# A change to a kernel

A Trainium2 kernel in Tile. Each change is traced through the code before it is run; then its result is given, and at the end why.

## The inputs

From the reference program:

~~~python
D_MODEL = 1024
BATCH = 1
SEQ = 256
DEPTH = 2
D_MIX = D_MODEL
N_ATTN_HEADS = 8
HEAD_DIM = 64
D_ATTN = N_ATTN_HEADS * HEAD_DIM
D_LRU = D_MIX - D_ATTN
N_LRU_BLOCKS = 8
LRU_BLOCK = D_LRU // N_LRU_BLOCKS
CONV_WIDTH = 4
LRU_C = 8.0
DILATED_PATTERNS = ((128, 1), (512, 4), (2048, 16))
N_BUCKETS = 32
MAX_DISTANCE = 2048
D_IN = 3 * D_ATTN + 2 * D_LRU
D_FF_DENSE = 2816
N_EXPERTS = 8
TOP_K = 2
D_FF_EXPERT = 3584
N_DENSE = (DEPTH + 1) // 2
N_MOE = DEPTH // 2
DEEPNORM_ALPHA = (2.0 * DEPTH) ** 0.25
DEEPNORM_BETA = (8.0 * DEPTH) ** -0.25
LN_EPS = 1e-5
RMS_EPS = 1e-6
NEG_INF = -1e30
kernel_name = 'hybrid_rglru_dilated_attn_moe'
f32 = jnp.float32
_drawn_inputs = setup_inputs
def setup_inputs(seed: int = 0) -> dict:
    key = jax.random.key(seed)
    ks = jax.random.split(key, 24)
    nrm = lambda k, shape, scale: jax.random.normal(k, shape, f32) * scale
    a0 = jax.random.uniform(ks[9], (DEPTH, D_LRU), f32, minval=0.9, maxval=0.999)
    s0 = a0 ** (1.0 / LRU_C)
    return {
        'x': nrm(ks[0], (BATCH, SEQ, D_MODEL), 1.0),
        'w_in': nrm(ks[1], (DEPTH, D_MODEL, D_IN), D_MODEL ** -0.5),
        'conv_w': nrm(ks[2], (DEPTH, CONV_WIDTH, 1, D_LRU), CONV_WIDTH ** -0.5),
        'conv_b': nrm(ks[3], (DEPTH, D_LRU), 0.01),
        'w_a': nrm(ks[4], (DEPTH, N_LRU_BLOCKS, LRU_BLOCK, LRU_BLOCK), LRU_BLOCK ** -0.5),
        'b_a': nrm(ks[5], (DEPTH, D_LRU), 0.01),
        'w_x': nrm(ks[6], (DEPTH, N_LRU_BLOCKS, LRU_BLOCK, LRU_BLOCK), LRU_BLOCK ** -0.5),
        'b_x': nrm(ks[7], (DEPTH, D_LRU), 0.01),
        'lru_lambda': jnp.log(s0) - jnp.log1p(-s0),
        'rel_bias': nrm(ks[8], (N_BUCKETS, N_ATTN_HEADS), 0.5),
        'g_attn': 1.0 + nrm(ks[10], (DEPTH, D_ATTN), 0.02),
        'g_lru': 1.0 + nrm(ks[11], (DEPTH, D_LRU), 0.02),
        'w_out': nrm(ks[12], (DEPTH, D_MIX, D_MODEL), D_MIX ** -0.5 * DEEPNORM_BETA),
        'ln1_g': 1.0 + nrm(ks[13], (DEPTH, D_MODEL), 0.02),
        'ln1_b': nrm(ks[14], (DEPTH, D_MODEL), 0.01),
        'ln2_g': 1.0 + nrm(ks[15], (DEPTH, D_MODEL), 0.02),
        'ln2_b': nrm(ks[16], (DEPTH, D_MODEL), 0.01),
        'ffn_w_gate': nrm(ks[17], (N_DENSE, D_MODEL, D_FF_DENSE), D_MODEL ** -0.5),
        'ffn_w_up': nrm(ks[18], (N_DENSE, D_MODEL, D_FF_DENSE), D_MODEL ** -0.5),
        'ffn_w_down': nrm(ks[19], (N_DENSE, D_FF_DENSE, D_MODEL), D_FF_DENSE ** -0.5 * DEEPNORM_BETA),
        'router_w': nrm(ks[20], (N_MOE, D_MODEL, N_EXPERTS), D_MODEL ** -0.5),
        'moe_w_gate': nrm(ks[21], (N_MOE, N_EXPERTS, D_MODEL, D_FF_EXPERT), D_MODEL ** -0.5),
        'moe_w_up': nrm(ks[22], (N_MOE, N_EXPERTS, D_MODEL, D_FF_EXPERT), D_MODEL ** -0.5),
        'moe_w_down': nrm(ks[23], (N_MOE, N_EXPERTS, D_FF_EXPERT, D_MODEL), D_FF_EXPERT ** -0.5 * DEEPNORM_BETA),
    }
def setup_inputs(seed=0):
    import zlib
    import numpy as np
    out = dict(_drawn_inputs(seed))
    spreads = {}
    factors = {'b_a': 22.949, 'b_x': 8.0, 'g_attn': 6.386, 'g_lru': 11.953}
    for name, (base, spread) in spreads.items():
        noise = np.random.default_rng([zlib.crc32(name.encode()), seed]).standard_normal(out[name].shape)
        drawn = base * np.exp(spread * noise) if base else spread * noise
        out[name] = __import__('jax').numpy.asarray(drawn.astype(out[name].dtype))
    for name, factor in factors.items():
        out[name] = (out[name] * factor).astype(out[name].dtype)
    return out
~~~

## The kernel

This version passes the check below. Parts that the changes do not touch are left out, as marked.

~~~python
import math
from contextlib import ExitStack
import concourse.bass as bass
import concourse.tile as tile
from concourse import mybir
from concourse.bass import ds
from concourse._compat import with_exitstack
F32 = mybir.dt.float32
F32R = mybir.dt.float32r
I32 = mybir.dt.int32
AF = mybir.ActivationFunctionType
ALU = mybir.AluOpType
AX = mybir.AxisListType
P = 128
D = 1024
S = 256
H = 8
DA = 512
DIN = 2560
FD = 2816
FE = 3584
E = 8
DEPTH = 2
ALPHA = (2.0 * DEPTH) ** 0.25
LN_EPS = 1e-5
RMS_EPS = 1e-6
GELU_C = math.sqrt(2.0 / math.pi)
KC = D // P
UNSEL = 1024.0
NHI = 4
NM4 = 11
NM2 = 8
NW_BASE = 3
NW_MX = 3
NW_EXTRA = 6
LOOK = 2
class WeightStream:
    def __init__(self, tc, pool, units):
        self.nc = tc.nc
        self.units = units
        self.loaded = 0
        self.n_hi = 0
        self.n_lo = 0
        self.taken = 0
        self.w = {}
        self.hl = {}
        self.owner = {}
        self.free = [(pool, f"w{j}") for j in range(NW_BASE)]
        self.ring = {p: [(pool, f"{p}{j}") for j in range(NHI)] for p in ("hi", "lo")}
        self.first = None
    def add_ring(self, pool, n):
        self.free += [(pool, f"w{j}") for j in range(n)]
        self._fill()
    def shrink_lo(self):
        self.free.append(self.ring["lo"].pop(0))
        self._fill()
    def _tile(self, slot, i, kind, dt):
        return slot[0].tile([P, 2048], dt, name=f"{kind}{i}", tag=slot[1])
    def _split_tile(self, i, kind):
        slot = self.ring[kind].pop(0)
        self.ring[kind].append(slot)
        return self._tile(slot, i, kind, F32R)
    def _fill(self):
        while self.free and self.loaded < len(self.units):
            self._load()
    def _load(self):
        i = self.loaded
        src, dims, scale = self.units[i]
        self.owner[i] = self.free.pop(0)
        w = self._tile(self.owner[i], i, "w", F32)
# ... lines 71 to 81 left out
    def _parts(self, i):
        scale = self.units[i][2]
        m = 2 if i == 0 or scale is not None else 1
        n = 2048 // m
        return [(slice(j * n, (j + 1) * n), scale[j] if scale is not None else None) for j in range(m)]
# ... lines 87 to 101 left out
    def _lo(self, engine=None):
# ... lines 103 to 105 left out
        V = engine or self.nc.vector
# ... lines 107 to 109 left out
        for a, sc in self._parts(i):
# ... lines 111 to 115 left out
            if i == 0:
                self.first[1](1)
        self.hl[i].append(lo)
        self.n_lo += 1
        self.free.append(self.owner.pop(i))
        self._fill()
    def ahead_hi(self, n=LOOK):
        while self.n_hi < min(len(self.units), self.taken + n):
            self._hi()
    def ahead(self, n=LOOK):
        while self.n_lo < min(len(self.units), self.taken + n):
            self._lo()
    def next(self, look=LOOK):
        i = self.taken
        while self.n_lo <= i:
            self._lo()
        self.taken += 1
        self.ahead(look)
        hi, lo = self.hl.pop(i)
        k = self.units[i][1][0]
        return (hi.rearrange("p (k n) -> p k n", k=k), lo.rearrange("p (k n) -> p k n", k=k))
@with_exitstack
def trunk(ctx, tc, x, xT, w_in, w_out, prm, wbd, rb, ohc, cst, ln1_g, ln1_b, ln2_g, ln2_b,
          ffn_w_gate, ffn_w_up, ffn_w_down, router_w, moe_w_gate, moe_w_up, moe_w_down, out):
    nc = tc.nc
    V, A, T, G = nc.vector, nc.scalar, nc.tensor, nc.gpsimd
    base = ctx.enter_context(tc.tile_pool(name="base", bufs=1))
    ps = ctx.enter_context(tc.tile_pool(name="ps", bufs=1, space=bass.MemoryType.PSUM))
    dram = ctx.enter_context(tc.tile_pool(name="dram", bufs=1, space=bass.MemoryType.DRAM))
    ctx.enter_context(tc.manual_schedule())
    cnt = [0]
    def sm(shape=None):
        cnt[0] += 1
        t = ps.tile([P, 512], F32, name=f"sm{cnt[0]}", tag="sm", bufs=4)
        if shape:
            t = t.rearrange("p (a b) -> p a b", a=shape)
        return t
    bank_pool = [None, None]
    def banks():
        if bank_pool[0] is not None:
            bank_pool[0].close()
        cnt[0] += 1
        bank_pool[0] = ExitStack()
        bank_pool[1] = bank_pool[0].enter_context(
            tc.tile_pool(name=f"banks{cnt[0]}", bufs=1, space=bass.MemoryType.PSUM, reuse_waits="tile"))
    def halves():
        cnt[0] += 1
        return [bank_pool[1].tile([P, 512], F32, name=f"acc{cnt[0]}_{i}", tag="acc", bufs=4) for i in range(2)]
    def big(shape=None):
        cnt[0] += 1
        t = bank_pool[1].tile([P, 1024], F32, name=f"big{cnt[0]}", tag="big", bufs=2)
        if shape:
            t = t.rearrange("p (a b) -> p a b", a=shape)
        return t
    def mm(o, l, r, first, last):
        T.matmul(o, l, r, start=first, stop=last)
    prms = base.tile([P, 144], F32, name="prms")
    units = []
    TS = [slice(0, P), slice(P, S)]
    HS = [slice(0, 512), slice(512, 1024)]
    def kblk(w, c0, n):
        return w[:, c0:c0 + n].rearrange("(k p) e -> p k e", p=P)
    def rblk(w, r0, n):
        return w[r0:r0 + n * P, :].rearrange("(k p) e -> p k e", p=P)
    def prm_col(L, i, c):
        j = L * 72 + i * 4 + c
        return prms[:, j:j + 1]
    def ln_col(L, which, gb, k):
        j = L * 72 + 40 + which * 16 + gb * 8 + k
        return prms[:, j:j + 1]
    def mixer_units(L):
        w = w_in[L]
        for c0 in (1536, 1792, 0, 256, 512, 768, 2048, 2304):
            units.append((kblk(w, c0, 256), (8, 256), None))
        for kh in range(2):
            units.append((w[kh * 512:(kh + 1) * 512, 1024:1536].rearrange("(k p) e -> p k e", p=P), (4, 512), None))
        for c in (4, 6, 0, 2):
            sc = [prm_col(L, 8 + (c + j) // 4, (c + j) % 4) for j in range(2)]
            units.append((rblk(w_out[L], c * P, 2), (2, 1024), sc))
    mixer_units(0)
    for fp in range(FD // 256):
        units.append((kblk(ffn_w_gate[0], fp * 256, 256), (8, 256), None))
        units.append((kblk(ffn_w_up[0], fp * 256, 256), (8, 256), None))
        if fp > 0:
            units.append((rblk(ffn_w_down[0], (fp - 1) * 256, 2), (2, 1024), None))
    units.append((rblk(ffn_w_down[0], FD - 256, 2), (2, 1024), None))
    mixer_units(1)
    NB = FE // 512
    blocks = [(e, b) for e in range(E) for b in range(NB)]
    def gu_src(w, e, b, kh):
        return w[0, e, kh * 512:(kh + 1) * 512, b * 512:(b + 1) * 512].rearrange("(k p) f -> p k f", p=P)
    for i, (e, b) in enumerate(blocks):
        for w in (moe_w_gate, moe_w_up):
            for kh in range(2):
                units.append((gu_src(w, e, b, kh), (4, 512), None))
        if i > 0:
            e1, b1 = blocks[i - 1]
            for j in range(2):
                units.append((rblk(moe_w_down[0, e1], b1 * 512 + j * 256, 2), (2, 1024), None))
    for j in range(2):
        units.append((rblk(moe_w_down[0, E - 1], (NB - 1) * 512 + j * 256, 2), (2, 1024), None))
    wpool = ctx.enter_context(tc.tile_pool(name="wpool", bufs=1))
    U = WeightStream(tc, wpool, units)
    mxs = ExitStack()
    mxp = mxs.enter_context(tc.tile_pool(name="mxp", bufs=1, side="right"))
    xh = mxp.tile([P, KC, S], F32R, name="xh")
    xl = mxp.tile([P, KC, S], F32R, name="xl")
    ax = base.tile([P, 2, D], F32, name="ax")
    csts = base.tile([P, 640], F32, name="csts")
    ident = csts[:, 0:128]
    iota0 = csts[:, 128:256]
    iota1 = csts[:, 256:384]
    tri = csts[:, 384:512]
    jmask = csts[:, 512:640].rearrange("p (t a b) -> p t a b", t=2, a=8)
    trir = base.tile([P, P], F32R, name="trir")
    onesr = base.tile([P, P], F32R, name="onesr")
    ones = base.tile([P, 2], F32, name="ones")
    mhalf = base.tile([P, 1], F32, name="mhalf")
    V.memset(ones, 1.0)
    V.memset(mhalf, -0.5)
    V.tensor_scalar(onesr, ones[:, 0:1].to_broadcast([P, P]), 1.0, None, op0=ALU.mult)
    bias_t = mxp.tile([P, H, S], F32, name="bias_t")
    rw = base.tile([P, KC, E], F32, name="rw")
    lnp = ctx.enter_context(tc.tile_pool(name="lnp", bufs=1))
    def row_bcast(v):
        return bass.AP(tensor=v.tensor, offset=v.offset, ap=[[0, P], [1, D]])
    def ln_params(g, b, L):
        tg = lnq.tile([P, D], F32, name=f"lng{cnt[0]}", tag="lng")
        tb = lnq.tile([P, D], F32, name=f"lnb{cnt[0]}", tag="lnb")
        cnt[0] += 1
        nc.sync.dma_start(tg, row_bcast(g[L]))
        nc.sync.dma_start(tb, row_bcast(b[L]))
        return tg, tb
    def rsqrt(o, ms, eps, scale):
        V.tensor_scalar(o, ms, scale, eps, op0=ALU.mult, op1=ALU.add)
        G.tensor_tensor(out=o, in0=o, in1=mhalf, op=ALU.pow)
    class LayerNorm:
        def __init__(self, r, gb, o):
            self.r, self.gb, self.o = r, gb, o
            self.st = lnp.tile([P, 2, 6], F32, name=f"st{cnt[0]}", tag="st", bufs=2)
            self.mv = lnp.tile([P, 2], F32, name=f"mv{cnt[0]}", tag="mv", bufs=2)
            cnt[0] += 1
        def stats(self, hf):
            V.bn_stats(self.st[:, hf, :], self.r[:, HS[hf]])
        def apply(self):
            r, mv = self.r, self.mv
            V.bn_aggr(mv, self.st)
            rsqrt(mv[:, 1:2], mv[:, 1:2], LN_EPS, 1.0)
            for n in HS:
                V.scalar_tensor_tensor(r[:, n], r[:, n], mv[:, 0:1], self.gb[0][:, n],
                                       op0=ALU.subtract, op1=ALU.mult)
            for n in HS:
                V.scalar_tensor_tensor(self.o[:, n], r[:, n], mv[:, 1:2], self.gb[1][:, n],
                                       op0=ALU.mult, op1=ALU.add)
    def transpose_x(y, q, emit):
        p = sm(4)
        for j in range(4):
            k = q * 4 + j
            T.transpose(p[:, j, :], y[:, k * P:(k + 1) * P], ident)
        emit(slice(q * 4, q * 4 + 4), p)
    def run(mms, between={}):
        for i, m in enumerate(mms):
            if i in between:
                between[i]()
            mm(*m)
    rt = ctx.enter_context(tc.tile_pool(name="rt", bufs=1))
    xt = [rt.tile([P, D], F32, name=f"xt{t}") for t in range(2)]
    nsp8 = base.tile([P, 2, 4], F32, name="nsp8")
    setup = ExitStack()
    sp_ = setup.enter_context(tc.tile_pool(name="setup", bufs=1))
    xTs = sp_.tile([P, KC, S], F32, name="xTs")
    rbs = base.tile([33, H], F32, name="rbs")
    ohs = base.tile([33, 384], F32, name="ohs")
    vb = base.tile([H, 384], F32, name="vb")
    ev = base.tile([P, 2, 4], F32, name="ev")
    zv = base.tile([P, 2, 4], F32, name="zv")
    z2 = base.tile([P, 2, 4], F32, name="z2")
    sr = base.tile([P, 2, 4], F32, name="sr")
    def x_load(j):
        if j < 2:
            a = slice(j * 4, j * 4 + 4)
            nc.sync.dma_start(xTs[:, a, :], xT[:, a, :])
    xs = [0, 0]
    def x_split(part):
        j = xs[part]
        xs[part] += 1
        if j < 2:
            a = slice(j * 4, j * 4 + 4)
            if part == 0:
                A.activation(xh[:, a, :], xTs[:, a, :], AF.Copy)
            else:
                V.tensor_tensor(out=xl[:, a, :], in0=xTs[:, a, :], in1=xh[:, a, :].bitcast(F32), op=ALU.subtract)
    U.first = (x_load, x_split)
    x_load(0)
    x_split(0)
    x_split(1)
    U.ahead(1)
    nc.scalar.dma_start(prms, prm)
    nc.scalar.dma_start(rbs, rb)
    nc.scalar.dma_start(ohs, ohc)
    nc.scalar.dma_start(csts, cst)
    nc.scalar.dma_start(rw, router_w[0].rearrange("(k p) e -> p k e", p=P))
    U.ahead()
    def softplus():
        lam = prms.rearrange("p (l n) -> p l n", l=2)[:, :, 28:32]
        V.tensor_scalar(ev, lam, -1.0, None, op0=ALU.mult)
        V.tensor_tensor(out=ev, in0=ev, in1=lam, op=ALU.max)
        A.activation(ev, ev, AF.Exp, scale=-1.0)
        V.tensor_scalar(zv, ev, 2.0, None, op0=ALU.add)
        V.reciprocal(z2, zv)
        V.tensor_tensor(out=zv, in0=ev, in1=z2, op=ALU.mult)
        V.tensor_tensor(out=z2, in0=zv, in1=zv, op=ALU.mult)
        V.memset(sr, 1.0 / 17.0)
        for n in (15.0, 13.0, 11.0, 9.0, 7.0, 5.0, 3.0, 1.0):
            V.tensor_tensor(out=sr, in0=sr, in1=z2, op=ALU.mult)
            V.tensor_scalar(sr, sr, 1.0 / n, None, op0=ALU.add)
        V.tensor_tensor(out=sr, in0=sr, in1=zv, op=ALU.mult)
        V.tensor_scalar(ev, lam, -1.0, 0.0, op0=ALU.mult, op1=ALU.max)
        V.tensor_scalar(sr, sr, 2.0, None, op0=ALU.mult)
        V.tensor_tensor(out=sr, in0=sr, in1=ev, op=ALU.add)
        V.tensor_scalar(nsp8, sr, -8.0, None, op0=ALU.mult)
    def bias_setup():
        A.activation(trir, tri, AF.Copy)
        vps = sm()
        mm(vps[0:H, 0:384], rbs, ohs, True, True)
        V.tensor_copy(vb, vps[0:H, 0:384])
        vd = dram.tile([H, 384], F32, name="vd")
        vr = dram.tile([P, H, 384], F32, name="vr")
        nc.gpsimd.dma_start(vd, vb)
        nc.gpsimd.dma_start(vr.rearrange("p h n -> p (h n)"),
                            bass.AP(tensor=vd.tensor, offset=vd.offset, ap=[[0, P], [1, H * 384]]))
# ... lines 347 to 349 left out
    def proj_unit(p, w, o):
        wh, wl = w
        for c in range(2):
            cs = slice(c * P, (c + 1) * P)
            for k in range(KC):
                mm(p[:, c, o], wh[:, k, cs], xh[:, k, o], k == 0, False)
                mm(p[:, c, o], wh[:, k, cs], xl[:, k, o], False, False)
                mm(p[:, c, o], wl[:, k, cs], xh[:, k, o], False, k == KC - 1)
    def project():
        p = sm(2)
        proj_unit(p, U.next(), slice(0, S))
        return p
    def first_projects(prev):
# ... lines 363 to 365 left out
        for t in range(2):
            p = sm(2)
            mms = []
            for j in range(2):
                wh, wl = w[j]
                for k in range(KC):
                    mms.append((p[:, j, :], xh[:, k, TS[t]], wh[:, k, :], k == 0, False))
                    mms.append((p[:, j, :], xh[:, k, TS[t]], wl[:, k, :], False, False))
                for k in range(KC):
                    mms.append((p[:, j, :], xl[:, k, TS[t]], wh[:, k, :], False, k == KC - 1))
            run(mms, {42: x_in[0], 47: x_in[1]} if t == 0 else {})
            if t == 0:
                x_in[2]()
            res.append(p)
        return res
    def transpose_pair(src):
        p = sm(2)
        for c in range(2):
            for t in range(2):
                T.transpose(p[:, c, TS[t]], src(t, c), ident)
        return p
    def down_mm(acc, first, last, lh, ll, wh, wl):
        for hf in range(2):
            mm(acc[hf], lh, wh[:, HS[hf]], first, False)
            mm(acc[hf], lh, wl[:, HS[hf]], False, False)
        for hf in range(2):
            mm(acc[hf], ll, wh[:, HS[hf]], False, last)
    def mixer(L, pool, prev):
        def mt(shape, name, dt=F32):
            n = math.prod(shape[1:])
            tag = {1024: "m4", 512: "m2"}.get(n, name)
            return pool.tile(shape, dt, name=f"{name}_{L}", tag=tag, bufs={"m4": NM4, "m2": NM2}.get(tag, 1))
# ... lines 398 to 402 left out
        def conv(j, p):
            for c in range(2):
                cc = 2 * j + c
                A.activation(uc[:, cc, :], p[:, c, :], AF.Identity, scale=prm_col(L, 3, cc), bias=prm_col(L, 4, cc))
                for w, sh in ((2, 1), (1, 2), (0, 3)):
                    V.scalar_tensor_tensor(uc[:, cc, sh:], p[:, c, :S - sh], prm_col(L, w, cc), uc[:, cc, sh:],
                                           op0=ALU.mult, op1=ALU.add)
        def project_to(dst, j, scale):
            p = project()
            A.activation(dst[:, 2 * j:2 * j + 2, :], p, AF.Copy, scale=scale)
# ... lines 413 to 444 left out
        V.tensor_tensor(out=rg, in0=av, in1=av, op=ALU.mult)
        V.scalar_tensor_tensor(th, rg, 1.0, th, op0=ALU.add, op1=ALU.mult)
        V.tensor_tensor(out=ig, in0=ig, in1=uc, op=ALU.mult)
        project_to(kT, 1, 1.0)
        A.activation(th, th, AF.Sqrt, scale=-0.25)
        V.tensor_tensor(out=ig, in0=ig, in1=th, op=ALU.mult)
# ... lines 451 to 454 left out
        def project_gate(j):
            p = project()
            o = slice(2 * j, 2 * j + 2)
            A.activation(gt[:, o, :], p, AF.Copy)
            A.activation(tg[:, o, :], p, AF.Square)
# ... lines 460 to 463 left out
        Z = mt([P, 2, H], "Z")
# ... lines 465 to 474 left out
        def exps(par):
            for t, Pt in enumerate((P0[par], P1[par])):
                for c in range(4):
                    h = 2 * c + par
                    A.activation(Pt[:, c, :], Pt[:, c, :], AF.Exp, bias=mx[:, t, par, c:c + 1],
                                 accum_out=Z[:, t, h:h + 1])
# ... lines 481 to 493 left out
        V.tensor_scalar(tg, tg, 0.044715, 1.0, op0=ALU.mult, op1=ALU.add)
        V.tensor_tensor(out=tg, in0=tg, in1=gt, op=ALU.mult)
        A.activation(tg, tg, AF.Tanh, scale=GELU_C)
        V.scalar_tensor_tensor(gt, tg, 1.0, gt, op0=ALU.add, op1=ALU.mult)
        V.tensor_tensor(out=gt, in0=gt, in1=uc, op=ALU.mult)
        for kh in range(2):
# ... lines 500 to 508 left out
        if L == DEPTH - 1:
            mxs.close()
            U.add_ring(moe_stack.enter_context(tc.tile_pool(name="wr", bufs=1, side="right",
# ... lines 512 to 519 left out
        V.tensor_tensor(out=Ll, in0=gt, in1=Lh.bitcast(F32), op=ALU.subtract)
# ... lines 521 to 535 left out
        def out_l(u):
            wh, wl = U.next(2)
            for t in range(2):
                if u == 0:
                    pl[t] = big(2)
                p = pl[t]
                for j in range(2):
                    c = 2 * u + j
                    down_mm((p[:, 0, :], p[:, 1, :]), c == 0, c == 3, Lh[:, c, TS[t]], Ll[:, c, TS[t]],
                            wh[:, j, :], wl[:, j, :])
        def out_r(t):
            V.scalar_tensor_tensor(r[t], pl[t].rearrange("p a b -> p (a b)"), rl[:, t:t + 1], r[t],
                                   op0=ALU.mult, op1=ALU.add)
# ... lines 549 to 561 left out
        O = mt([P, 2, H, 64], "O")
# ... lines 563 to 591 left out
        def mms(t, hf):
            p = pas[t][hf] = sm()
            n = HS[hf]
            m = []
            for c in range(4):
                wh, wl = wA[c // 2]
                m.append((p, Ah[:, c, TS[t]], wh[:, c % 2, n], c == 0, False))
                m.append((p, Ah[:, c, TS[t]], wl[:, c % 2, n], False, False))
            for c in range(4):
                m.append((p, Al[:, c, TS[t]], wA[c // 2][0][:, c % 2, n], False, c == 3))
            return m
        def add(t, hf):
            n = HS[hf]
            V.scalar_tensor_tensor(r[t][:, n], pas[t][hf], ra[:, t:t + 1], r[t][:, n], op0=ALU.mult, op1=ALU.add)
        return mms, add, gb
    def dense(pool, prev):
        nfp = FD // 256
        def split(src):
            hhl = pool.tile([P, 2, 2, S], F32R, name=f"hhl{cnt[0]}", tag="m4", bufs=NM4)
            cnt[0] += 1
            A.activation(hhl[:, 0], src, AF.Copy)
            V.tensor_tensor(out=hhl[:, 1], in0=src, in1=hhl[:, 0].bitcast(F32), op=ALU.subtract)
            return hhl
        def glu(pg, pu):
            sg = pool.tile([P, 2, S], F32, name=f"sg{cnt[0]}", tag="m2", bufs=NM2)
            A.activation(sg, pg, AF.Silu)
            V.tensor_tensor(out=sg, in0=sg, in1=pu, op=ALU.mult)
            return split(sg)
        def down(fp, t, w, hhl):
            for j in range(2):
                down_mm(acc[t], fp == 0 and j == 0, fp == nfp - 1 and j == 1,
                        hhl[:, 0, j, TS[t]], hhl[:, 1, j, TS[t]], w[0][:, j, :], w[1][:, j, :])
        px = first_projects(prev)
# ... lines 625 to 627 left out
        sg = pool.tile([P, 2, S], F32, name="sgx", tag="m2", bufs=NM2)
        for t in range(2):
            A.activation(sg[:, t, :], px[t][:, 0, :], AF.Silu)
            V.tensor_tensor(out=sg[:, t, :], in0=sg[:, t, :], in1=px[t][:, 1, :], op=ALU.mult)
        for fp in range(1, nfp):
            pg = project()
            if fp == 1:
                hprev = split(transpose_pair(lambda t, c: sg[:, t, c * P:(c + 1) * P]))
            pu = project()
            if fp == nfp - 1:
                U.ahead(3)
            hcur = glu(pg, pu)
            if fp < nfp - 1:
                w = U.next()
                for t in range(2):
                    down(fp - 1, t, w, hprev)
            hprev, hold = hcur, hprev
        U._lo(G)
        w = [U.next(1), U.next(0)]
        hh = [hold, hprev]
        def mms(t, hf):
            n = HS[hf]
            m = []
            for c in range(4):
                h, (wh, wl) = hh[c // 2], w[c // 2]
                m.append((acc[t][hf], h[:, 0, c % 2, TS[t]], wh[:, c % 2, n], False, False))
                m.append((acc[t][hf], h[:, 0, c % 2, TS[t]], wl[:, c % 2, n], False, False))
                m.append((acc[t][hf], h[:, 1, c % 2, TS[t]], wh[:, c % 2, n], False, c == 3))
            return m
        def add(t, hf):
            n = HS[hf]
            V.tensor_tensor(out=ax[:, t, n], in0=ax[:, t, n], in1=acc[t][hf], op=ALU.add)
        return mms, add, gb
    setup.close()
    moe_stack = ExitStack()
    mx_stack = ExitStack()
    lnq = mx_stack.enter_context(tc.tile_pool(name="lnq", bufs=1))
    mpool = mx_stack.enter_context(tc.tile_pool(name="mpool", bufs=1))
    def x_emit(t):
        def emit(a, p):
            h = xh[:, a, TS[t]]
            A.activation(h, p, AF.Copy)
            V.tensor_tensor(out=xl[:, a, TS[t]], in0=p, in1=h.bitcast(F32), op=ALU.subtract)
        return emit
    def scaled(t):
        A.activation(ax[:, t, :], xt[t], AF.Copy, scale=ALPHA)
    def boundary(f):
        mms, add, gb = f
        ln = [LayerNorm(ax[:, t, :], gb, xt[t]) for t in range(2)]
        for hf in range(2):
            run(mms(0, hf))
            add(0, hf)
            ln[0].stats(hf)
        ln[0].apply()
        run(mms(1, 0))
        add(1, 0)
        ln[1].stats(0)
        run(mms(1, 1), {8: lambda: transpose_x(xt[0], 0, x_emit(0)), 11: lambda: transpose_x(xt[0], 1, x_emit(0))})
        U.ahead_hi(3)
        scaled(0)
        add(1, 1)
        ln[1].stats(1)
        ln[1].apply()
        def rest():
            U.ahead(2)
            scaled(1)
        return [lambda: transpose_x(xt[1], 0, x_emit(1)), lambda: transpose_x(xt[1], 1, x_emit(1)), rest]
    f = mixer(0, mpool, None)
    f = dense(mpool, f)
    f = mixer(1, mpool, f)
    xf = [mpool.tile([P, 4, S], F32, name=f"xf{q}", tag="m4", bufs=NM4) for q in range(2)]
    def xf_emit(t):
        def emit(a, p):
            A.activation(xf[a.start // 4][:, :, TS[t]], p, AF.Copy)
        return emit
    mms, add, gb = f
    ln = [LayerNorm(ax[:, t, :], gb, xt[t]) for t in range(2)]
    for t in range(2):
        for hf in range(2):
            run(mms(t, hf))
            add(t, hf)
            ln[t].stats(hf)
        ln[t].apply()
    plg = sm()
    for t in range(2):
        for q in range(2):
            transpose_x(xt[t], q, xf_emit(t))
        for k in range(KC):
            mm(plg[:, t * E:(t + 1) * E], xf[k // 4][:, k % 4, TS[t]], rw[:, k, :], k == 0, k == KC - 1)
        scaled(t)
        if t == 0:
            U._hi()
    U.ahead_hi(4)
    mx_stack.close()
    banks()
    ep = moe_stack.enter_context(tc.tile_pool(name="ep", bufs=1, reuse_waits="tile"))
    wx = moe_stack.enter_context(tc.tile_pool(name="wx", bufs=1, side="right", reuse_waits="tile"))
    U.add_ring(wx, NW_EXTRA)
    for i in range(2):
        U._lo(G)
    lg = rt.tile([P, 2, E], F32, name="lg")
    cmp = ep.tile([P, 2, E, 2, E], F32, name="cmp", tag="oht")
    rank = rt.tile([P, 2, E], F32, name="rank")
    sel = rt.tile([P, 2, E], F32R, name="sel")
    pr = rt.tile([P, 2, E], F32, name="pr")
    pos = rt.tile([P, 2, E], F32, name="pos")
    mxl = rt.tile([P, 2], F32, name="mxl")
    zs = rt.tile([P, 2], F32, name="zs")
    cntf = rt.tile([P, 1], F32, name="cntf")
    cnti = rt.tile([1, 1], I32, name="cnti")
# ... lines 738 to 740 left out
    V.tensor_tensor(out=cmp[:, :, :, 0, :], in0=lj, in1=le, op=ALU.is_equal)
    V.tensor_tensor(out=cmp[:, :, :, 0, :], in0=cmp[:, :, :, 0, :], in1=jmask, op=ALU.mult)
    V.tensor_tensor(out=cmp[:, :, :, 1, :], in0=lj, in1=le, op=ALU.is_gt)
    V.tensor_reduce(out=rank, in_=cmp.rearrange("p t e a j -> p t e (a j)"), op=ALU.add, axis=AX.X)
    V.tensor_scalar(sel, rank, 1.5, None, op0=ALU.is_lt)
    pp = sm()
    mm(pp[:, 0:2 * E], trir, sel.rearrange("p t e -> p (t e)"), True, False)
    mm(pp[:, E:2 * E], onesr, sel[:, 0, :], False, True)
    V.tensor_copy(pos, pp[:, 0:2 * E].rearrange("p (t e) -> p t e", t=2))
    selv = sel.bitcast(F32)
    def one_hot(pool, iota, posc, name):
        oh = pool.tile([P, 2, P], F32, name=name, tag="oh", bufs=2)
        for t in range(2):
            V.tensor_scalar(oh[:, t, :], iota, posc(t), None, op0=ALU.is_equal)
        return oh
    def gather(oh, dst):
        for q in range(2):
            p = sm(4)
            for j in range(4):
                k = q * 4 + j
                for t in range(2):
                    mm(p[:, j, :], xt[t][:, k * P:(k + 1) * P], oh[:, t, :], t == 0, t == 1)
            dst(q, p)
    def transposed_one_hot(pool, oh, name):
        p = sm()
        for t in range(2):
            T.transpose(p[:, t * P:(t + 1) * P], oh[:, t, :], ident)
        oht = pool.tile([P, 2, P], F32R, name=name, tag="oht")
        V.tensor_copy(oht, p[:, 0:2 * P].rearrange("p (t n) -> p t n", t=2))
        return oht
    def y_split(pool, a, name):
        y = [pool.tile([P, 512], F32R, name=f"{name}{i}", tag=f"y{i}") for i in range(2)]
        A.activation(y[0], a, AF.Copy)
        V.tensor_tensor(out=y[1], in0=a, in1=y[0].bitcast(F32), op=ALU.subtract)
        return y
    def combine(oht, y, hf, prc):
        for t in range(2):
            p = sm()
            mm(p, oht[:, t, :], y[0], True, False)
            mm(p, oht[:, t, :], y[1], False, True)
            V.scalar_tensor_tensor(ax[:, t, HS[hf]], p, prc(t), ax[:, t, HS[hf]], op0=ALU.mult, op1=ALU.add)
    st = {}
    ohe = {}
    def expert_one_hot(e):
        ohe[e] = one_hot(ep, iota0, lambda t: pos[:, t, e:e + 1], f"oh{e}")
    def start_expert(e):
        gh = ep.tile([P, KC, P], F32R, name=f"gh{e}", tag="gh")
        gl = ep.tile([P, KC, P], F32R, name=f"gl{e}", tag="gl")
        def dst(q, p):
            a = slice(q * 4, q * 4 + 4)
            A.activation(gh[:, a, :], p, AF.Copy)
            V.tensor_tensor(out=gl[:, a, :], in0=p, in1=gh[:, a, :].bitcast(F32), op=ALU.subtract)
        gather(ohe[e], dst)
        st[e] = (gh, gl)
    def moe_project(gh, gl, between=None):
        p = sm()
        for kh in range(2):
            wh, wl = U.next()
            if kh == 1 and between is not None:
                between()
            for k in range(4):
                kk = kh * 4 + k
                mm(p, gh[:, kk, :], wh[:, k, :], kk == 0, False)
                mm(p, gh[:, kk, :], wl[:, k, :], False, False)
                mm(p, gl[:, kk, :], wh[:, k, :], False, kk == KC - 1)
        return p
    acc = {}
    def transpose_block(e, b, h):
        p = sm(4)
        for j in range(4):
            T.transpose(p[:, j, :], h[:, j * P:(j + 1) * P], ident)
        hh = ep.tile([P, 4, P], F32R, name=f"hh{e}_{b}", tag="hh")
        hl = ep.tile([P, 4, P], F32R, name=f"hl{e}_{b}", tag="hl")
        A.activation(hh, p, AF.Copy)
        V.tensor_tensor(out=hl, in0=p, in1=hh.bitcast(F32), op=ALU.subtract)
        return hh, hl
    def down_block(e, b, h, hh, hl):
        if b == 0:
            acc[e] = halves()
        a = acc[e]
        for u in range(2):
            wh, wl = U.next()
            for j in range(2):
                c = u * 2 + j
                first = b == 0 and c == 0
                last = b == NB - 1 and c == 3
                for hf in range(2):
                    n = slice(hf * 512, (hf + 1) * 512)
                    mm(a[hf], hh[:, c, :], wh[:, j, n], first, False)
                    mm(a[hf], hh[:, c, :], wl[:, j, n], False, False)
                for hf in range(2):
                    n = slice(hf * 512, (hf + 1) * 512)
                    mm(a[hf], hl[:, c, :], wh[:, j, n], False, last)
    def finish_expert(e):
        oht = transposed_one_hot(ep, ohe[e], f"oht{e}")
        for hf in range(2):
            y = y_split(ep, acc[e][hf], f"y{e}_{hf}_")
            yield
            combine(oht, y, hf, lambda t: pr[:, t, e:e + 1])
    expert_one_hot(0)
    V.tensor_reduce(out=mxl, in_=lg, op=ALU.max, axis=AX.X, negate=True)
    for t in range(2):
# ... lines 843 to 845 left out
    start_expert(0)
    pc = sm()
    for t in range(2):
        mm(pc[:, 0:E], onesr, sel[:, t, :], t == 0, t == 1)
    V.tensor_reduce(out=cntf, in_=pc[:, 0:E], op=ALU.max, axis=AX.X)
    V.tensor_copy(cnti, cntf[0:1, 0:1])
    V.tensor_tensor(out=pr, in0=pr, in1=selv, op=ALU.mult)
    V.tensor_reduce(out=zs, in_=pr, op=ALU.add, axis=AX.X)
    V.reciprocal(zs, zs)
    V.tensor_tensor(out=pr, in0=pr, in1=zs[:, :, None].to_broadcast([P, 2, E]), op=ALU.mult)
    pend = None
    for e, b in blocks:
        gh, gl = st[e]
        hhl = []
        pg = moe_project(gh, gl, None if pend is None else lambda: hhl.extend(transpose_block(*pend)))
        h = ep.tile([P, 512], F32, name=f"h{e}_{b}", tag="h")
        A.activation(h, pg, AF.Silu)
        if b == 1 and e > 0:
            next(fin)
        pu = moe_project(gh, gl)
        V.tensor_tensor(out=h, in0=h, in1=pu, op=ALU.mult)
        if b == NB - 1 and e + 1 < E:
            start_expert(e + 1)
        if pend is not None:
            down_block(*pend, *hhl)
            if b == 1 and e > 0:
                next(fin, None)
            if b == 0:
                fin = finish_expert(e - 1)
                next(fin)
        if b == 2 and e + 1 < E:
            expert_one_hot(e + 1)
        pend = (e, b, h)
    down_block(*pend, *transpose_block(*pend))
    gbt = wpool.tile([P, 2, D], F32, name="gb2", tag="w0")
    nc.sync.dma_start(gbt[:, 0, :], row_bcast(ln2_g[1]))
    nc.sync.dma_start(gbt[:, 1, :], row_bcast(ln2_b[1]))
    gb2 = (gbt[:, 0, :], gbt[:, 1, :])
    for _ in finish_expert(E - 1):
        pass
    moe_stack.close()
    mc = nc.values_load(cnti[0:1, 0:1], min_val=0, max_val=S)
    with tc.If(mc > P):
        with tc.For_i(0, E, 1) as e:
            with tc.tile_pool(name="ov", bufs=1) as ov, tc.tile_pool(name="ow", bufs=2) as ow:
                pc = ov.tile([P, 2], F32, name="pc")
                wc = ov.tile([P, 2], F32, name="wc")
                for src, dst in ((pos, pc), (pr, wc)):
                    V.tensor_copy(dst[:, :, None], src[:, :, ds(e, 1)])
                oh = one_hot(ov, iota1, lambda t: pc[:, t:t + 1], "oho")
                gx = ov.tile([P, KC, P], F32, name="gx")
                def dst(q, p):
                    A.activation(gx[:, q * 4:q * 4 + 4, :], p, AF.Copy)
                gather(oh, dst)
                oacc = halves()
                for b in range(NB):
                    pgu = []
                    for w in (moe_w_gate, moe_w_up):
                        p = sm()
                        for kh in range(2):
                            wt = ow.tile([P, 4, 512], F32, name=f"wo{cnt[0]}", tag="wo")
                            nc.sync.dma_start(wt, w[0, ds(e, 1), kh * 512:(kh + 1) * 512, b * 512:(b + 1) * 512]
                                              .rearrange("o (k p) f -> p (o k) f", p=P))
                            for k in range(4):
                                kk = kh * 4 + k
                                mm(p, gx[:, kk, :], wt[:, k, :], kk == 0, kk == KC - 1)
                        pgu.append(p)
                    h = ov.tile([P, 512], F32, name=f"ho{b}", tag="ho")
                    A.activation(h, pgu[0], AF.Silu)
# ... lines 915 to 918 left out
                    hT = ov.tile([P, 4, P], F32, name=f"hT{b}", tag="hT")
                    A.activation(hT, p, AF.Copy)
                    for u in range(2):
                        wt = ow.tile([P, 2, D], F32, name=f"wd{b}_{u}", tag="wo")
                        r0 = b * 512 + u * 256
                        nc.sync.dma_start(wt, moe_w_down[0, ds(e, 1), r0:r0 + 256, :]
                                          .rearrange("o (k p) d -> p (o k) d", p=P))
                        for j in range(2):
                            c = u * 2 + j
                            for hf in range(2):
                                mm(oacc[hf], hT[:, c, :], wt[:, j, hf * 512:(hf + 1) * 512],
                                   b == 0 and c == 0, b == NB - 1 and c == 3)
                oht = transposed_one_hot(ov, oh, "ohto")
                for hf in range(2):
                    combine(oht, y_split(ov, oacc[hf], f"yo{hf}_"), hf, lambda t: wc[:, t:t + 1])
    for t in range(2):
        ln = LayerNorm(ax[:, t, :], gb2, xt[t])
# ... lines 936 to 940 left out
_NAMES = ["x", "xT", "w_in", "w_out", "prm", "wbd", "rb", "ohc", "cst", "ln1_g", "ln1_b", "ln2_g", "ln2_b",
          "ffn_w_gate", "ffn_w_up", "ffn_w_down", "router_w", "moe_w_gate", "moe_w_up", "moe_w_down"]
def _layout(i):
    import numpy as np
    f = np.float32
    a = {k: np.ascontiguousarray(v) for k, v in i.items()}
    r = {k: a[k] for k in _NAMES if k in a}
    x = a["x"].reshape(S, D)
    r["x"] = x
    r["xT"] = np.ascontiguousarray(x.T.reshape(KC, P, S).transpose(1, 0, 2))
    def cols(v):
        return v.reshape(-1, 4, P).transpose(2, 0, 1).reshape(P, -1)
    prm = []
    for L in range(DEPTH):
        prm.append(cols(np.concatenate([a["conv_w"][L, :, 0], a["conv_b"][L][None], a["b_a"][L][None],
                                        a["b_x"][L][None], a["lru_lambda"][L][None], a["g_attn"][L][None],
                                        a["g_lru"][L][None]])))
        prm += [a[n][L].reshape(KC, P).T for n in ("ln1_g", "ln1_b", "ln2_g", "ln2_b")]
    r["prm"] = np.ascontiguousarray(np.concatenate(prm, axis=1))
    wbd = np.zeros((DEPTH, P, 2, 4, P), f)
    for g, n in enumerate(("w_a", "w_x")):
        for c in range(4):
            for s in range(2):
# ... lines 964 to 966 left out
    order = [0, 2, 4, 6, 1, 3, 5, 7]
    r["rb"] = np.ascontiguousarray(np.concatenate([a["rel_bias"][:, order], np.ones((1, H), f)]))
    d = 255 - np.arange(384)
    max_exact = 16
    dd = np.maximum(d, 1).astype(f)
    large = max_exact + (np.log(dd / max_exact) / np.log(2048 / max_exact) * (32 - max_exact)).astype(np.int32)
    bucket = np.where(d < max_exact, np.maximum(d, 0), np.minimum(large, 31))
    m = (d >= 0) * ((d <= 128).astype(f) + (d % 4 == 0) + (d % 16 == 0))
    ohc = np.zeros((33, 384), f)
    ok = m > 0
    ohc[bucket[ok], np.nonzero(ok)[0]] = 1.0
    ohc[32] = np.where(ok, np.log(np.maximum(m, 1)), -1e30)
    r["ohc"] = ohc
    n = np.arange(P)
    cst = np.zeros((P, 640), f)
    cst[:, 0:128] = np.eye(P)
    cst[:, 128:256] = n[None] - UNSEL
    cst[:, 256:384] = n[None] + P - UNSEL
    cst[:, 384:512] = (n[:, None] < n[None]) - UNSEL * np.eye(P)
    cst[:, 512:640] = np.tile((np.arange(8)[None] < np.arange(8)[:, None]).reshape(1, 64), 2)
    r["cst"] = cst
    return r
def kernel(**inputs):
    import numpy as np
    import concourse.bacc as bacc
    from concourse.bass_utils import run_bass_kernel_spmd
    nc = bacc.Bacc("TRN2", target_bir_lowering=False, num_devices=1)
    data = _layout({k: np.asarray(v) for k, v in inputs.items()})
    arrays, args = {}, []
    for name in _NAMES:
        v = data[name]
        arrays[f"in_{name}_dram"] = v
        args.append(nc.dram_tensor(f"in_{name}_dram", v.shape, mybir.dt.from_np(v.dtype), kind="ExternalInput").ap())
    args.append(nc.dram_tensor("out_0_dram", (S, D), F32, kind="ExternalOutput").ap())
    with tile.TileContext(nc) as tc:
        trunk(tc, *args)
    r = run_bass_kernel_spmd(nc, [arrays], core_ids=[0])
    return r.results[0]["out_0_dram"].reshape(1, S, D)
~~~

## The check

Each version is built for the chip and then run in the instruction-level simulator with its race detector on. The run must end, and the outputs must be finite and agree with the reference within bounds. A version can fail by a data race, a semaphore race, a deadlock, NaN or inf, wrong values, a read of memory that it has not written, or a refusal by the build. The simulator fills memory that was never written with NaN and refuses most reads of bytes that still belong to an earlier tile. Tile gives a tile its slot at its first write; tiles of one tag take their slots in the order in which the code first writes them, while other ready work may be reordered; a deadlock over slots is found when the kernel is built.

## Change 1, to the kernel above

~~~diff
--- before.py
+++ after.py
@@ -32,7 +32,7 @@
 NM2 = 8
 NW_BASE = 3
 NW_MX = 3
-NW_EXTRA = 6
+NW_EXTRA = 7
 LOOK = 2
 class WeightStream:
     def __init__(self, tc, pool, units):
@@ -169,7 +169,6 @@
         return t
     def mm(o, l, r, first, last):
         T.matmul(o, l, r, start=first, stop=last)
-    prms = base.tile([P, 144], F32, name="prms")
     units = []
     TS = [slice(0, P), slice(P, S)]
     HS = [slice(0, 512), slice(512, 1024)]
@@ -192,41 +191,47 @@
         for c in (4, 6, 0, 2):
             sc = [prm_col(L, 8 + (c + j) // 4, (c + j) % 4) for j in range(2)]
             units.append((rblk(w_out[L], c * P, 2), (2, 1024), sc))
-    mixer_units(0)
-    for fp in range(FD // 256):
-        units.append((kblk(ffn_w_gate[0], fp * 256, 256), (8, 256), None))
-        units.append((kblk(ffn_w_up[0], fp * 256, 256), (8, 256), None))
-        if fp > 0:
-            units.append((rblk(ffn_w_down[0], (fp - 1) * 256, 2), (2, 1024), None))
-    units.append((rblk(ffn_w_down[0], FD - 256, 2), (2, 1024), None))
-    mixer_units(1)
     NB = FE // 512
     blocks = [(e, b) for e in range(E) for b in range(NB)]
-    def gu_src(w, e, b, kh):
-        return w[0, e, kh * 512:(kh + 1) * 512, b * 512:(b + 1) * 512].rearrange("(k p) f -> p k f", p=P)
-    for i, (e, b) in enumerate(blocks):
-        for w in (moe_w_gate, moe_w_up):
-            for kh in range(2):
-                units.append((gu_src(w, e, b, kh), (4, 512), None))
-        if i > 0:
-            e1, b1 = blocks[i - 1]
-            for j in range(2):
-                units.append((rblk(moe_w_down[0, e1], b1 * 512 + j * 256, 2), (2, 1024), None))
-    for j in range(2):
-        units.append((rblk(moe_w_down[0, E - 1], (NB - 1) * 512 + j * 256, 2), (2, 1024), None))
+    def all_units():
+        mixer_units(0)
+        for fp in range(FD // 256):
+            units.append((kblk(ffn_w_gate[0], fp * 256, 256), (8, 256), None))
+            units.append((kblk(ffn_w_up[0], fp * 256, 256), (8, 256), None))
+            if fp > 0:
+                units.append((rblk(ffn_w_down[0], (fp - 1) * 256, 2), (2, 1024), None))
+        units.append((rblk(ffn_w_down[0], FD - 256, 2), (2, 1024), None))
+        mixer_units(1)
+        def gu_src(w, e, b, kh):
+            return w[0, e, kh * 512:(kh + 1) * 512, b * 512:(b + 1) * 512].rearrange("(k p) f -> p k f", p=P)
+        for i, (e, b) in enumerate(blocks):
+            for w in (moe_w_gate, moe_w_up):
+                for kh in range(2):
+                    units.append((gu_src(w, e, b, kh), (4, 512), None))
+            if i > 0:
+                e1, b1 = blocks[i - 1]
+                for j in range(2):
+                    units.append((rblk(moe_w_down[0, e1], b1 * 512 + j * 256, 2), (2, 1024), None))
+        for j in range(2):
+            units.append((rblk(moe_w_down[0, E - 1], (NB - 1) * 512 + j * 256, 2), (2, 1024), None))
     wpool = ctx.enter_context(tc.tile_pool(name="wpool", bufs=1))
+    lnp = ctx.enter_context(tc.tile_pool(name="lnp", bufs=1))
+    rt = ctx.enter_context(tc.tile_pool(name="rt", bufs=1))
+    mx_stack = ExitStack()
+    lnq = mx_stack.enter_context(tc.tile_pool(name="lnq", bufs=1))
+    prms = lnq.tile([P, 144], F32, name="prms")
+    all_units()
     U = WeightStream(tc, wpool, units)
     mxs = ExitStack()
     mxp = mxs.enter_context(tc.tile_pool(name="mxp", bufs=1, side="right"))
     xh = mxp.tile([P, KC, S], F32R, name="xh")
     xl = mxp.tile([P, KC, S], F32R, name="xl")
     ax = base.tile([P, 2, D], F32, name="ax")
-    csts = base.tile([P, 640], F32, name="csts")
+    csts = base.tile([P, 384], F32, name="csts")
     ident = csts[:, 0:128]
-    iota0 = csts[:, 128:256]
-    iota1 = csts[:, 256:384]
-    tri = csts[:, 384:512]
-    jmask = csts[:, 512:640].rearrange("p (t a b) -> p t a b", t=2, a=8)
+    iota = csts[:, 128:256]
+    jmask = csts[:, 256:384].rearrange("p (t a b) -> p t a b", t=2, a=8)
+    tri = mxp.tile([P, P], F32, name="tri")
     trir = base.tile([P, P], F32R, name="trir")
     onesr = base.tile([P, P], F32R, name="onesr")
     ones = base.tile([P, 2], F32, name="ones")
@@ -235,8 +240,7 @@
     V.memset(mhalf, -0.5)
     V.tensor_scalar(onesr, ones[:, 0:1].to_broadcast([P, P]), 1.0, None, op0=ALU.mult)
     bias_t = mxp.tile([P, H, S], F32, name="bias_t")
-    rw = base.tile([P, KC, E], F32, name="rw")
-    lnp = ctx.enter_context(tc.tile_pool(name="lnp", bufs=1))
+    rw = lnq.tile([P, KC, E], F32, name="rw")
     def row_bcast(v):
         return bass.AP(tensor=v.tensor, offset=v.offset, ap=[[0, P], [1, D]])
     def ln_params(g, b, L):
@@ -278,15 +282,14 @@
             if i in between:
                 between[i]()
             mm(*m)
-    rt = ctx.enter_context(tc.tile_pool(name="rt", bufs=1))
     xt = [rt.tile([P, D], F32, name=f"xt{t}") for t in range(2)]
     nsp8 = base.tile([P, 2, 4], F32, name="nsp8")
     setup = ExitStack()
-    sp_ = setup.enter_context(tc.tile_pool(name="setup", bufs=1))
+    sp_ = setup.enter_context(tc.tile_pool(name="setup", bufs=1, side="right"))
     xTs = sp_.tile([P, KC, S], F32, name="xTs")
-    rbs = base.tile([33, H], F32, name="rbs")
-    ohs = base.tile([33, 384], F32, name="ohs")
-    vb = base.tile([H, 384], F32, name="vb")
+    rbs = mxp.tile([33, H], F32, name="rbs")
+    ohs = mxp.tile([33, 384], F32, name="ohs")
+    vb = mxp.tile([H, 384], F32, name="vb")
     ev = base.tile([P, 2, 4], F32, name="ev")
     zv = base.tile([P, 2, 4], F32, name="zv")
     z2 = base.tile([P, 2, 4], F32, name="z2")
@@ -313,7 +316,8 @@
     nc.scalar.dma_start(prms, prm)
     nc.scalar.dma_start(rbs, rb)
     nc.scalar.dma_start(ohs, ohc)
-    nc.scalar.dma_start(csts, cst)
+    nc.scalar.dma_start(csts, cst[:, 0:384])
+    nc.scalar.dma_start(tri, cst[:, 384:512])
     nc.scalar.dma_start(rw, router_w[0].rearrange("(k p) e -> p k e", p=P))
     U.ahead()
     def softplus():
@@ -660,8 +664,6 @@
         return mms, add, gb
     setup.close()
     moe_stack = ExitStack()
-    mx_stack = ExitStack()
-    lnq = mx_stack.enter_context(tc.tile_pool(name="lnq", bufs=1))
     mpool = mx_stack.enter_context(tc.tile_pool(name="mpool", bufs=1))
     def x_emit(t):
         def emit(a, p):
@@ -748,8 +750,8 @@
     mm(pp[:, E:2 * E], onesr, sel[:, 0, :], False, True)
     V.tensor_copy(pos, pp[:, 0:2 * E].rearrange("p (t e) -> p t e", t=2))
     selv = sel.bitcast(F32)
-    def one_hot(pool, iota, posc, name):
-        oh = pool.tile([P, 2, P], F32, name=name, tag="oh", bufs=2)
+    def one_hot(pool, posc, name):
+        oh = pool.tile([P, 2, P], F32, name=name, tag="oh")
         for t in range(2):
             V.tensor_scalar(oh[:, t, :], iota, posc(t), None, op0=ALU.is_equal)
         return oh
@@ -782,7 +784,7 @@
     st = {}
     ohe = {}
     def expert_one_hot(e):
-        ohe[e] = one_hot(ep, iota0, lambda t: pos[:, t, e:e + 1], f"oh{e}")
+        ohe[e] = one_hot(ep, lambda t: pos[:, t, e:e + 1], f"oh{e}")
     def start_expert(e):
         gh = ep.tile([P, KC, P], F32R, name=f"gh{e}", tag="gh")
         gl = ep.tile([P, KC, P], F32R, name=f"gl{e}", tag="gl")
@@ -866,6 +868,7 @@
         V.tensor_tensor(out=h, in0=h, in1=pu, op=ALU.mult)
         if b == NB - 1 and e + 1 < E:
             start_expert(e + 1)
+            expert_one_hot(e)
         if pend is not None:
             down_block(*pend, *hhl)
             if b == 1 and e > 0:
@@ -873,8 +876,8 @@
             if b == 0:
                 fin = finish_expert(e - 1)
                 next(fin)
-        if b == 2 and e + 1 < E:
-            expert_one_hot(e + 1)
+        if b == 2:
+            expert_one_hot(min(e + 1, E - 1))
         pend = (e, b, h)
     down_block(*pend, *transpose_block(*pend))
     gbt = wpool.tile([P, 2, D], F32, name="gb2", tag="w0")
@@ -892,7 +895,8 @@
                 wc = ov.tile([P, 2], F32, name="wc")
                 for src, dst in ((pos, pc), (pr, wc)):
                     V.tensor_copy(dst[:, :, None], src[:, :, ds(e, 1)])
-                oh = one_hot(ov, iota1, lambda t: pc[:, t:t + 1], "oho")
+                V.tensor_scalar(pc, pc, -float(P), None, op0=ALU.add)
+                oh = one_hot(ov, lambda t: pc[:, t:t + 1], "oho")
                 gx = ov.tile([P, KC, P], F32, name="gx")
                 def dst(q, p):
                     A.activation(gx[:, q * 4:q * 4 + 4, :], p, AF.Copy)
@@ -978,12 +982,11 @@
     ohc[32] = np.where(ok, np.log(np.maximum(m, 1)), -1e30)
     r["ohc"] = ohc
     n = np.arange(P)
-    cst = np.zeros((P, 640), f)
+    cst = np.zeros((P, 512), f)
     cst[:, 0:128] = np.eye(P)
     cst[:, 128:256] = n[None] - UNSEL
-    cst[:, 256:384] = n[None] + P - UNSEL
     cst[:, 384:512] = (n[:, None] < n[None]) - UNSEL * np.eye(P)
-    cst[:, 512:640] = np.tile((np.arange(8)[None] < np.arange(8)[:, None]).reshape(1, 64), 2)
+    cst[:, 256:384] = np.tile((np.arange(8)[None] < np.arange(8)[:, None]).reshape(1, 64), 2)
     r["cst"] = cst
     return r
 def kernel(**inputs):
~~~

### Trace

1. The diff, hunk by hunk.
   - `NW_EXTRA` 6→7: one more 8 KiB slot in pool `wx`.
   - `prms` moves from `base` to `lnq`, and unit building goes into `all_units()`.
   - `lnp`, `rt`, `mx_stack` and `lnq` open earlier.
   - `csts` shrinks from 640 to 384 columns. `iota0`/`iota1` become one `iota`, `jmask` moves to 256:384, and `tri` becomes its own `mxp` tile.
   - `rw` goes to `lnq`. `setup` goes to the right side. `rbs`, `ohs` and `vb` go to `mxp`.
   - The `cst` DMA is split in two.
   - `one_hot` loses its iota argument and `bufs=2`.
   - `expert_one_hot` is called again at b == 6 and, for every expert, at b == 2.
   - The overflow loop subtracts P from `pc`.
   - `_layout` writes a `cst` of 512 columns.

2. Names. `prm_col` reads `prms` when `mixer_units(0)` runs. That now happens in `all_units()`, one line after `prms = lnq.tile(...)` and before `WeightStream(tc, wpool, units)`. `blocks` and `NB` stay outside the function, and the block loop reads them there. `gu_src` becomes local; the printed overflow loop builds its own slices. The order of the appended units is identical, so `next()` calls still match units.

3. Constants. Host columns are 0:128 eye, 128:256 n-1024, 256:384 jmask, 384:512 tri. The device loads `cst[:, 0:384]` into `csts` and `cst[:, 384:512]` into `tri`. `jmask` is `csts[:, 256:384]`, 128 columns viewed as 2×8×8. Every region has a writer under its new name. Two printed `nc.scalar.dma_start` calls precede `bias_setup`'s read `A.activation(trir, tri, AF.Copy)`, and Tile tracks that dependency.

4. Does the single iota still select the overflow tokens? `trir` has -1024 on its diagonal, so a selected token has pos = rank - 1024, for example rank 130 → -894. The old match was n+128-1024 = -894 at n = 2. Now pc = -894-128 = -1022, and n-1024 = -1022 at n = 2. A selected token of rank 5 gives -1147, below -1024, with no match. An unselected token has pos between 0 and 256 and after the subtraction at least -128, while iota ends at -897: no match. All are small integers and exact in fp32. The in-place `V.tensor_scalar(pc, pc, ...)` follows both copies and reads written bytes.

5. Can the single `oh` slot hand a wrong tile to a reader? By hand:
   - Start: oh0 is written and `start_expert(0)` gathers with it.
   - (0,2): `expert_one_hot(1)` takes the slot. oh0's readers, the gather matmuls, were issued long before.
   - (0,6): `start_expert(1)` gathers with oh1, then `expert_one_hot(0)` rewrites oh0.
   - (1,0): after `down_block`, `finish_expert(0)` runs to its first yield, including `transposed_one_hot(ep, ohe[0])`. The dictionary holds the rebuilt tile.
   - (1,2): oh2. (1,6): gather 2, then oh1 again. (2,0): finish 1.
   - Last: (6,2) oh7; (6,6) gather 7, then oh6; (7,0) finish 6; (7,2) `min(8, 7)` = 7 writes oh7. At (7,6) the guard `e + 1 < E` is false, so oh7 survives to `finish_expert(7)`.

   Each read therefore finds the current owner of the slot, with the right expert's values. `pos` is not altered between the rebuilds.

6. Could that slot form a cycle? At (e,6) the Vector write of the rebuilt oh waits for gather matmuls that PE received earlier. The preceding Vector `gl` subtractions already need those same matmuls, so no later PE work is involved. At (e,2) the write waits for two transposes issued at (e,0), or at e = 0 for the gather matmuls of `start_expert(0)`. Their destination `sm()` needs readers already in program order. Every wait points backward, and a cycle needs one that points forward.

7. Lifetimes. `mxs.close()` comes in mixer 1, while the printed uses of `tri`, `rbs`, `ohs` and `vb` are in `bias_setup`, whose remaining lines and call site are left out. `rw` is last read by the `plg` matmuls, before `mx_stack.close()`. `prms` is last needed by scaled units: these are mixer units, taken before the MoE. `_parts` gives later units a scale of None. The final LayerNorm uses `gbt`, not `ln_col`, in the printed lines.

8. Pool nesting. On the left: base, wpool, lnp, rt, lnq, then mpool; `mx_stack.close()` drops mpool and then lnq. On the right: mxp, then setup; `setup.close()` precedes the mixers and therefore `mxs.close()`. `wr` and `wx` follow on the right. Both sides stay last-in first-out. Several `mxp` tiles are declared after `setup` opens, as `base` tiles are declared after `wpool` opens.

9. MoE space in bytes, rounding small tiles to 32 or 64.
   - base: ax 8192 + csts 1536 + trir/onesr 1024 + ones/mhalf 64 + nsp8 32 + ev/zv/z2/sr 128 = 10976.
   - wpool: 11 × 8192 = 90112. lnp: 192.
   - rt: 8192 + 448 = 8640.
   - ep: oht 1024, oh 1024, gh+gl 8192, y 4096, hh+hl 4096, h 2048 = 20480.
   - wr: 3 × 8192 = 24576, if its left-out argument is `NW_MX`. wx: 7 × 8192 = 57344.

   The sum is 212320. The Trainium skill's SBUF page gives about 208 KiB usable, so about 500 bytes remain. Small tiles in left-out lines could only use that remainder.

10. Mixer space. The moved tiles change side or pool, not size, and `csts`+`tri` is 512 bytes smaller than before. Peak: 109920 + lnq 9024 + m4/m2 61440 + mxp 28192 = 208576 plus small tiles, below the former total by those 512. In the setup phase 118944 + 28192 + 8192 = 155328.

11. The seventh `wx` slot. `add_ring` appends (wx, "w6") and `_fill` issues one more load. Its bytes may lie over old mpool or mxp tiles, whose accessors all come earlier in program order; `reuse_waits="tile"` names waits for them. Ownership is kept per unit in `owner`, so each slot returns to its own pool and tag. `_load`, `_hi` and part of `_lo` are partly left out, and nothing in the change touches them.

12. Weighing. The one-hot rebuilds, the shifted comparison, the constant columns and the lifetimes all agree. The riskiest new access is the read of `ohe[e]` in `finish_expert` through one slot, closed by `expert_one_hot(e)` after `start_expert(e + 1)` and by `min(e + 1, E - 1)` for the last expert. The remaining risk is a build refusal over space, with about 500 bytes to spare on the printed tiles. The forecast is a pass.

Verdict before the run: it passes the check (chance of passing: 86 in 100).

### Result

The version passed the check.

## Why change 1 passed

A near version deadlocked:

~~~text
DeadlockException: Deadlock detected!
Tile oh6_10163 (needed by I-10164, InstTensorScalarPtr from kernel.py::756) is waiting for a slot of tag 'oh' of pool 'ep' (bufs=1); all of that tag's slots are held by oh7_9684.
Tile w366_10170 (needed by I-10171, InstDMACopy from kernel.py::79) is waiting for a slot of tag 'w0' of pool 'wr' (bufs=1); all of that tag's slots are held by w353_9880.
If the tiles on a line above must be live at the same time, raise bufs= for their tag or give some of them another tag.
  line 1004, in kernel: with tile.TileContext(nc) as tc:
~~~

From that version to this one:

~~~diff
--- before.py
+++ after.py
@@ -877,6 +877,6 @@
                 fin = finish_expert(e - 1)
                 next(fin)
-        if b == 2 and e + 1 < E:
-            expert_one_hot(e + 1)
+        if b == 2:
+            expert_one_hot(min(e + 1, E - 1))
         pend = (e, b, h)
     down_block(*pend, *transpose_block(*pend))
~~~

The place that could most easily break is the single `oh` slot around the last two experts.

At (6,6), `start_expert(7)` gathers with the oh7 made at (6,2). `expert_one_hot(6)` then needs the slot for a rebuilt oh6, which `finish_expert(6)` transposes at (7,0).

In the near version, `if b == 2 and e + 1 < E:` makes no one-hot at e = 7. `ohe[7]` therefore stays the (6,2) tile, and `finish_expert(E - 1)` transposes it after the block loop. A tile is released only after all its accessors. The new oh6 thus waits for transposes that stand behind its own write and readers in program order. The message names exactly this pair: oh6_10163 is "waiting for a slot of tag 'oh'", "held by oh7_9684". The w366 line, held by w353_9880, is likely the weight stream stalled behind it.

Here `expert_one_hot(min(e + 1, E - 1))` writes a fresh oh7 at (7,2). The older oh7 then has the (6,6) gather as its last reader, before the rebuilt oh6, and every slot wait points backward. Experts 0 to 5 follow the same pattern with the next expert's one-hot.

The deciding rule is that a slot frees only after its tile's last access. It comes from Tile's release rule and the message.

On a chip. No chip run of this version is shown, and a pass in the simulator leaves that open.

The trace in hindsight. The forecast was right. Step 5 decided it: it walked the `oh` owners to the last expert and found that (7,2) writes oh7 anew. Step 6 adds that every wait points backward. Step 5 spoke mainly of which values a reader finds; what the rebuild prevents is a slot cycle. The pass settles the build's space doubt of step 9, where the sum of 212320 bytes recounts correctly. Steps 7, 9 and 11 rested partly on left-out lines: the `bias_setup` call, the argument of `wr`, and the bodies of `_load` and `_hi`.

To carry over. When a tag is cut to one buffer and its tile is rebuilt for a late reader, follow the dictionary entry through the last iteration. A guard that skips the final rebuild leaves the late reader holding an older tile, whose slot an intervening tile already needs.
